# A change to a kernel

A Trainium2 kernel in raw Bass. Each change is traced through the code before it is run; then its result is given, and at the end why.

## The inputs

From the reference program:

~~~python
D_MODEL = 1024
BATCH = 1
SEQ = 256
DEPTH = 2
DEC_BATCH = 1
DEC_SEQ = 32
PAST_LEN = 128
CHUNK = 64
Q_BLOCK = 128
HEAD_DIM = 64
ROPE_THETA = 10000.0
N_HEADS_A = 4
N_KV_A = 2
WINDOW_A = 128
N_HEADS_B = 4
N_IDX_HEADS = 4
IDX_DIM = 64
TOPK_MAX = 256
N_HEADS_C = 4
N_HEADS_D = 4
Q_LORA = 256
KV_LORA = 128
NOPE_DIM = 64
ROPE_DIM = 32
V_DIM_D = 64
D_MIX = (N_HEADS_A + N_HEADS_B + N_HEADS_C) * HEAD_DIM + N_HEADS_D * V_DIM_D
D_FF = 2816
DN_ALPHA = (2 * DEPTH) ** 0.25
DN_BETA = (8 * DEPTH) ** -0.25
LN_EPS = 1e-5
RMS_EPS = 1e-6
IN_SPLITS = (
    N_HEADS_A * HEAD_DIM, N_KV_A * HEAD_DIM, N_KV_A * HEAD_DIM,
    N_HEADS_B * HEAD_DIM, HEAD_DIM, HEAD_DIM,
    N_IDX_HEADS * IDX_DIM, IDX_DIM, N_IDX_HEADS,
    N_HEADS_C * HEAD_DIM, N_HEADS_C * HEAD_DIM, N_HEADS_C * HEAD_DIM,
    Q_LORA, KV_LORA, ROPE_DIM,
)
D_IN = sum(IN_SPLITS)
kernel_name = 'hybrid_streaming_encoder_step'
_drawn_inputs = setup_inputs
def setup_inputs(seed: int = 0) -> dict:
    key = jax.random.key(seed)
    ks = jax.random.split(key, 24)
    def nrm(k, shape, scale):
        return jax.random.normal(k, shape, jnp.float32) * scale
    win = min(WINDOW_A, PAST_LEN)
    return {
        'x_prompt': nrm(ks[0], (BATCH, SEQ, D_MODEL), 1.0),
        'x_sample': nrm(ks[1], (DEC_BATCH, DEC_SEQ, D_MODEL), 1.0),
        'cache_a_k': nrm(ks[2], (DEPTH, DEC_BATCH, win, N_KV_A, HEAD_DIM), 1.0),
        'cache_a_v': nrm(ks[3], (DEPTH, DEC_BATCH, win, N_KV_A, HEAD_DIM), 1.0),
        'cache_b_k': nrm(ks[4], (DEPTH, DEC_BATCH, PAST_LEN, HEAD_DIM), 1.0),
        'cache_b_v': nrm(ks[5], (DEPTH, DEC_BATCH, PAST_LEN, HEAD_DIM), 1.0),
        'cache_b_kidx': nrm(ks[6], (DEPTH, DEC_BATCH, PAST_LEN, IDX_DIM), 1.0),
        'cache_c_k': nrm(ks[7], (DEPTH, DEC_BATCH, PAST_LEN, N_HEADS_C, HEAD_DIM), 1.0),
        'cache_c_v': nrm(ks[8], (DEPTH, DEC_BATCH, PAST_LEN, N_HEADS_C, HEAD_DIM), 1.0),
        'cache_d_ckv': nrm(ks[9], (DEPTH, DEC_BATCH, PAST_LEN, KV_LORA), 1.0),
        'cache_d_krope': nrm(ks[10], (DEPTH, DEC_BATCH, PAST_LEN, ROPE_DIM), 1.0),
        'ln_g': 1.0 + nrm(ks[11], (DEPTH, 3, D_MODEL), 0.02),
        'ln_b': nrm(ks[12], (DEPTH, 3, D_MODEL), 0.02),
        'ffn_gate': nrm(ks[13], (DEPTH, 2, D_MODEL, D_FF), D_MODEL ** -0.5),
        'ffn_up': nrm(ks[14], (DEPTH, 2, D_MODEL, D_FF), D_MODEL ** -0.5),
        'ffn_down': nrm(ks[15], (DEPTH, 2, D_FF, D_MODEL), DN_BETA * D_FF ** -0.5),
        'w_in': nrm(ks[16], (DEPTH, D_MODEL, D_IN), D_MODEL ** -0.5),
        'attn_sinks': nrm(ks[17], (DEPTH, N_HEADS_A), 0.5),
        'g_cq': 1.0 + nrm(ks[18], (DEPTH, Q_LORA), 0.02),
        'g_ckv': 1.0 + nrm(ks[19], (DEPTH, KV_LORA), 0.02),
        'w_uq': nrm(ks[20], (DEPTH, Q_LORA, N_HEADS_D * (NOPE_DIM + ROPE_DIM)), Q_LORA ** -0.5),
        'w_ukv': nrm(ks[21], (DEPTH, KV_LORA, N_HEADS_D * (NOPE_DIM + V_DIM_D)), KV_LORA ** -0.5),
        'w_o': nrm(ks[22], (DEPTH, D_MIX, D_MODEL), DN_BETA * D_MIX ** -0.5),
    }
def setup_inputs(seed=0):
    import zlib
    import numpy as np
    out = dict(_drawn_inputs(seed))
    spreads = {}
    factors = {'cache_c_k': 4.801,
     'cache_d_krope': 3.36,
     'attn_sinks': 54.134,
     'g_cq': 8.0,
     'g_ckv': 2.867}
    for name, (base, spread) in spreads.items():
        noise = np.random.default_rng([zlib.crc32(name.encode()), seed]).standard_normal(out[name].shape)
        drawn = base * np.exp(spread * noise) if base else spread * noise
        out[name] = __import__('jax').numpy.asarray(drawn.astype(out[name].dtype))
    for name, factor in factors.items():
        out[name] = (out[name] * factor).astype(out[name].dtype)
    return out
~~~

## The kernel

This version passes the check below. Parts that the changes do not touch are left out, as marked.

~~~python
from contextlib import ExitStack
import concourse.bass as bass
from concourse import mybir
ALU = mybir.AluOpType
ACT = mybir.ActivationFunctionType
F32 = mybir.dt.float32
F32R = mybir.dt.float32r
BF16 = mybir.dt.bfloat16
AX_X = mybir.AxisListType.X
P = 128
DEPTH = 2
D_MODEL, D_FF = 1024, 2816
SEQ, DEC, PAST = 256, 32, 128
TOK = SEQ + DEC
KEYS = TOK + PAST
SKEYS = PAST + DEC
KD = D_MODEL // P
KF = D_FF // P
HD = 64
Q_LORA, KV_LORA, ROPE_D = 256, 128, 32
V_A, V_B, V_C, W_I = 0, 128, 192, 448
V_TOK = 452
TOPK_PROMPT, TOPK_SAMPLE = min(256, SEQ // 4), min(256, SKEYS // 4)
DN_ALPHA = (2 * DEPTH) ** 0.25
LN_EPS, RMS_EPS = 1e-5, 1e-6
HIDE = -1e30
TAKEN = -3e38
CH = 2048
GU_CHUNKS = KF
DOWN_SPLIT = (8, 8, 6)
DOWN_CHUNKS = 4 * len(DOWN_SPLIT)
FFN_CHUNKS = GU_CHUNKS + DOWN_CHUNKS
TM_CHUNKS, FM_CHUNKS = 2, 9
MIX_CHUNKS = TM_CHUNKS + FM_CHUNKS + 1
WO_CHUNKS = 4
FFN0_AT, MIX_AT = 0, FFN_CHUNKS
# ... lines 37 to 46 stand in the diff
def chunk_width(local):
    for at in (FFN0_AT, FFN1_AT):
        if at + GU_CHUNKS <= local < at + FFN_CHUNKS:
            return DOWN_SPLIT[(local - at - GU_CHUNKS) % 3] * 256
    if MIX_AT <= local < MIX_AT + TM_CHUNKS:
        return 4 * V_TOK
    if local == MIX_AT + TM_CHUNKS + 7:
        return 8 * P
    if local == WO_AT - 1:
# ... lines 56 to 67 left out
def encoder_program(nc, weights, x_in, ln_gb, rms_g, sinks, k_cache, v_cache, tables, mats, masks,
                    out_y, out_k, out_ka, out_v, out_vs, out_va):
    ctx = ExitStack()
    with ctx:
# ... lines 72 to 82 left out
        raw, _ = sb("raw", [P, NRAW, CH])
        w_high, _ = sb("w_high", [P, NSPLIT, CH], F32R)
        w_low, _ = sb("w_low", [P, NSPLIT, CH], F32R)
        hT, _ = sb("hT", [P, KD, TOK])
        x_high, _ = sb("x_high", [P, KD, TOK], F32R)
        x_low, _ = sb("x_low", [P, KD, TOK], F32R)
        z_at = at[0]
        z, _ = sb("z", [P, KD, TOK])
# ... lines 91 to 93 left out
        tab, _ = sb("tab", [P, 2, 2, TOK])
        mat, _ = sb("mat", [P, 5, P])
        msk, _ = sb("msk", [P, 1024], BF16)
        gb, _ = sb("gb", [P, DEPTH, 3, 2, KD])
        rg, _ = sb("rg", [P, DEPTH, 3])
        snk, _ = sb("snk", [P, DEPTH, 9])
        eps, _ = sb("eps", [P, 1])
        c_z, _ = sb("c_z", [P, 1792], offset=at[0])
        zsq, _ = sb("zsq", [P, 2, TOK])
        zsum, _ = sb("zsum", [P, 2, TOK])
        zsqsum, _ = sb("zsqsum", [P, 2, TOK])
        msq, _ = sb("msq", [P, TOK])
        var, _ = sb("var", [P, TOK])
        rstd, _ = sb("rstd", [P, TOK])
# ... lines 108 to 117 left out
        qd, _ = sb("qd", [96, 4, TOK], offset=e)
        cq_x, e = sb("cq_x", [P, 2, TOK], offset=e)
# ... lines 120 to 140 left out
        ps = ctx.enter_context(nc.psum_tensor("ps", [P, 8, 512], F32))
        swap_r, swap_a, ident, ones, later = (mat[:, i, :] for i in range(5))
        m_blk0, m_a1, m_c1 = msk[:, 0:128], msk[:, 128:384], msk[:, 384:640]
        m_strict, id_bf = msk[:, 640:896], msk[:, 896:1024]
        zeros_bf, _ = sb("zeros_bf", [P, 160], BF16, offset=max(ends))
        rep_bf, _ = sb("rep_bf", [32, P], BF16, offset=max(ends) + 320)
        def sem(name):
            return ctx.enter_context(nc.semaphore(name))
# ... lines 149 to 155 left out
        high_ready = sem("high_ready")
        low_ready = sem("low_ready")
        chunk_used = sem("chunk_used")
        x_high_ready, x_low_ready = sem("x_high_ready"), sem("x_low_ready")
        h_ready = sem("h_ready")
        silu_ready, gated_ready = sem("silu_ready"), sem("gated_ready")
        hid_high_ready, hid_low_ready = sem("hid_high_ready"), sem("hid_low_ready")
        tile6_ready = sem("tile6_ready")
        z_ready = sem("z_ready")
# ... lines 165 to 171 stand in the diff
        values_copied = sem("values_copied")
        proj_copied = sem("proj_copied")
        swapped = sem("swapped")
        roped = sem("roped")
        latent_squared, latent_summed = sem("latent_squared"), sem("latent_summed")
        latent_rstd_ready, latent_ready = sem("latent_rstd_ready"), sem("latent_ready")
# ... lines 178 to 200 left out
        def gate_bank(t):
            return (0, 6, 4)[t % 3]
        def down_bank(q):
            return (6, 4)[q % 2]
        def by_pool(c):
            return c % LAYER_CHUNKS in POOL_LOW and c > 1
        def landed(c):
            return 16 * (c // NRAW + (c % NRAW > 0))
        def hidden(tensor, t, m):
            if isinstance(m, int):
                return tensor[:, t, :]
# ... lines 212 to 217 stand in the diff
        block = ctx.enter_context(nc.Block())
        @block.sync
        def _(sp):
            def load(l, local, m):
                c = l * LAYER_CHUNKS + local
# ... lines 223 to 225 left out
                if c >= NRAW:
                    sp.wait_ge(low_ready, TURN * m + (c - NRAW + 1))
# ... lines 228 to 242 left out
            for pair in range(4):
                sp.wait_ge(h_ready, KD * (3 * DEPTH - 1) + 2 * pair + 2)
# ... lines 245 to 247 left out
        def _(pool):
            pool.wait_ge(raw_landed[1], 16)
            for dst, src in ((tab, tables), (mat, mats), (gb, ln_gb), (rg, rms_g), (snk, sinks)):
# ... lines 251 to 254 left out
            links = [0]
            def link(ins):
                links[0] += 1
                ins.then_inc(pool_link, 1)
                pool.wait_ge(pool_link, links[0])
# ... lines 260 to 267 stand in the diff
            def low(l, local):
                c = l * LAYER_CHUNKS + local
                r, wh, wl = chunk(local)
                pool.wait_ge(low_ready, c)
                pool.wait_ge(high_ready, c + 1)
# ... lines 273 to 279 stand in the diff
                pool.wait_ge(values_copied, 3 * (l + 1))
                pool.dma_start(out_v[l], v_tok[:, 0:2, 0:448]).then_inc(stored, 16)
                pool.dma_start(out_vs[l], v_tok[0:32, 2, 0:448]).then_inc(stored, 16)
                pool.wait_ge(cache_landed, 32 * (l + 1))
                pool.dma_start(out_va[l], v_past[32:128, 0:128]).then_inc(stored, 16)
# ... lines 285 to 288 left out
                link(pool.tensor_copy(kd[64:96, :, :], kr))
                pool.dma_start(out_k[l], kT[:, :, 0:TOK]).then_inc(stored, 16)
                pool.dma_start(out_ka[l], kT[:, KA, TOK + 32:KEYS]).then_inc(stored, 16)
                low(l, WO_AT)
                pool.wait_ge(roped, 6 * l + 5)
                pool.wait_ge(low_ready, l * LAYER_CHUNKS + WO_AT + 1)
                for h in range(4):
                    link(pool.tensor_copy(qd[64:96, h, :], qd_rot[32 * h:32 * h + 32, :]))
                pool.sem_inc(d_rotated, 1)
# ... lines 298 to 308 stand in the diff
            def link(mm):
                links[0] += 1
                mm.then_inc(pe_link, 1)
                pe.wait_ge(pe_link, links[0])
            def three(out, wh, wl, xh, xl, first, last):
                pe.matmul(out, wh, xh, start=first, stop=False, skip_group_check=True)
                pe.matmul(out, wh, xl, start=False, stop=False, skip_group_check=True)
                return pe.matmul(out, wl, xh, start=False, stop=last, skip_group_check=True)
            def ffn(l, i):
                f, base = 2 * l + i, (FFN0_AT, FFN1_AT)[i]
                event = 3 * l + (0, 2)[i]
                def gate_up(t, k, m=0):
                    _, wh, wl = (a.rearrange("p (g k n) -> p g k n", g=2, k=KD) for a in chunk(base + t))
                    if l == i == t == 0:
                        if k < 6:
                            pe.wait_ge(first_low, k // 2 + 1)
                        else:
                            pe.wait_ge(low_ready, 1)
                    elif k == 0:
                        pe.wait_ge(low_ready, TURN * m + (l * LAYER_CHUNKS + base + t + 1))
                    if k == 0 and f * KF + t > 2:
                        pe.wait_ge(gated_ready, TURN * m + (f * KF + t - 2))
                    for g in range(2):
                        mm = three(ps[:, gate_bank(t) + g, 0:TOK], wh[:, g, k, :], wl[:, g, k, :],
# ... lines 333 to 346 stand in the diff
                            gate_up(t, k, m)
                for t in range(GU_CHUNKS - ALONE, GU_CHUNKS):
                    for k in range(KD):
                        gate_up(t, k)
                pe.wait_ge(gated_ready, f * KF + GU_CHUNKS - 1)
                for q in range(4):
                    if q > 1:
                        pe.wait_ge(z_ready, 5 * event + q - 1)
                    tile = 0
                    for third, n in enumerate(DOWN_SPLIT):
                        local = base + GU_CHUNKS + 3 * q + third
                        _, wh, wl = (a.rearrange("p (f n) -> p f n", f=n) for a in chunk(local))
                        pe.wait_ge(low_ready, l * LAYER_CHUNKS + local + 1)
# ... lines 360 to 362 left out
                        for j, d in order:
                            if q == 0 and d == 0:
                                pe.wait_ge(hid_low_ready, f * KF + tile + j + 1)
                            mm = three(ps[:, down_bank(q) + d, 0:TOK], wh[:, j, d * P:(d + 1) * P],
                                       wl[:, j, d * P:(d + 1) * P], hid_high[:, tile + j, :], hid_low[:, tile + j, :],
                                       tile + j == 0, tile + j == KF - 1)
                            if q == 3 and third == 2 and d == 0 and j == n - 1:
                                mm.then_inc(tile6_ready, 1)
                        tile += n
                        mm.then_inc(chunk_used, 1)
                stats_most(event)
            def stats_most(n):
                if n == 0:
                    pe.wait_ge(const_landed, 8 * 16)
# ... lines 377 to 386 stand in the diff
                    for _ in range(KEEP_CLOCK):
                        pe.matmul(ps[:, 5, :], id_bf, bcast(m_blk0, 4), start=True, stop=True)
            def swap(l, r):
                pe.wait_ge(proj_copied, FM_CHUNKS * l + ROPE_CHUNKS[r] + 1)
                ge(pe, roped, 6 * l + ROTATION[r])
                for j in range(2):
                    m = swap_r if (r == 2 and j == 0) else swap_a
                    mm = pe.matmul(ps[:, 6 + j, 0:TOK], m, rope_x[:, r % 2, j, :], start=True, stop=True)
                mm.then_inc(swapped, 1)
            def head(h):
                return slice(64 * (h % 2), 64 * (h % 2) + 64)
            def indexer(l, g):
# ... lines 399 to 403 left out
                for half in range(2):
                    for h in (half, half + 2):
                        q, k = qT[head(h), QI + h // 2, :], kT[head(h), KI, :]
                        if g == 0:
                            mm = pe.matmul(ps[:, 4 + h // 2, 256 * half:256 * half + 256], q[:, 128:256], k[:, 0:256],
                                           start=True, stop=True, skip_group_check=True)
                        if g == 1:
                            mm = pe.matmul(ps[:, 4, 128 * h:128 * h + 128], q[:, 0:128], k[:, 0:128],
                                           start=True, stop=True, skip_group_check=True)
                        if g == 1 + h // 2:
# ... lines 414 to 416 left out
                            mm = pe.matmul(ps[0:32, bank, at_ + PAST:at_ + SKEYS], q[:, SEQ:TOK], k[:, SEQ:TOK],
# ... lines 418 to 420 left out
                mm.then_inc(logits_ready, 1)
            def scores(l, s, groups, mask1, mask0, mask_s):
# ... lines 423 to 425 left out
                mm = pe.matmul(ps[:, 5, 0:SKEYS], rep_bf[:, :], mask_s, start=True, stop=False, skip_group_check=True)
                for group in groups:
                    link(mm)
                    last = group is groups[-1]
                    for h, q, k in group:
# ... lines 431 to 436 left out
                        mm = pe.matmul(ps[32 * h:32 * h + 32, 5, PAST:SKEYS], q[:, SEQ:TOK], k[:, SEQ:TOK],
# ... lines 438 to 441 left out
            def transposes(l, s):
                pe.wait_ge(probs_ready, 3 * l + s + 1)
                pr = prob[:, s % 2, :]
                for g in range(4):
# ... lines 446 to 452 left out
                    if g < 3:
                        for h in range(4):
                            src = pr[:, 128 * h:128 * h + 128] if g == 0 else \
                                pr[:, 512 + 256 * h + 128 * (g - 1):512 + 256 * h + 128 * g]
                            mm = pe.transpose(ps[:, bank, 128 * h:128 * h + 128], src, ident)
# ... lines 458 to 468 left out
            def weighted(l, run):
# ... lines 470 to 478 left out
                for h, o in enumerate(outs):
                    v0, v1, _, _ = values(name, h)
# ... lines 481 to 493 left out
                for h, o in enumerate(outs):
                    _, _, vp, vn = values(name, h)
                    past, new = (buffer[0:rows, a + 32 * h:a + 32 * h + 32] for rows, a in ((P, at_), (32, at_ + P)))
                    pe.matmul(o[:, 256:288], vp, past, start=True, stop=False, skip_group_check=True)
                    mm = pe.matmul(o[:, 256:288], vn, new, start=False, stop=True, skip_group_check=True)
                mm.then_inc(weighted_ready, 1)
# ... lines 500 to 506 left out
            def out_projection(l, local, side, bank, rows, tiles=(0, 1)):
                _, wh, wl = (a.rearrange("p (k n) -> p k n", k=4) for a in chunk(local))
                pe.wait_ge(low_ready, l * LAYER_CHUNKS + local + 1)
                names = WO_PARTS[(local - WO_AT) // 2]
                pe.wait_ge(o_low_ready, 4 * l + RUN.index(names[rows[-1] // 2]) + 1)
                for k in rows:
                    x = 2 * WO_ROW[names[k // 2]] + k % 2
                    for d in tiles:
                        c = (2 * side + d) * P
                        mm = three(ps[:, bank + d, 0:TOK], wh[:, k, c:c + P], wl[:, k, c:c + P], x_high[:, x, :],
                                   x_low[:, x, :], k == 0, k == 3)
                return mm
            def c_scores(l):
# ... lines 520 to 525 left out
                mm = pe.matmul(ps[:, 5, 128:256], id_bf, bcast(m_strict[:, 0:32], 4), start=False, stop=False,
                               skip_group_check=True)
                for half, group in enumerate(heads_of(QC, KC, False)):
                    link(mm)
                    for h, q, k in group:
# ... lines 531 to 534 left out
                        pe.matmul(ps[:, 5, 32 * h:32 * h + 32], k[:, TOK:KEYS], q[:, SEQ:TOK],
                                  start=False, stop=(half == 1), skip_group_check=True)
                        mm = pe.matmul(ps[0:32, 5, 128 + 32 * h:160 + 32 * h], k[:, SEQ:TOK], q[:, SEQ:TOK],
                                       start=False, stop=(half == 1), skip_group_check=True)
                mm.then_inc(c_sum_ready, 1)
            def mixer(l):
                event = 3 * l + 1
                for half in range(2):
                    local = MIX_AT + half
                    _, wh, wl = (a.rearrange("p (k n) -> p k n", k=4) for a in chunk(local))
# ... lines 545 to 556 stand in the diff
                    local = MIX_AT + TM_CHUNKS + i
                    tiles = chunk_width(local) // (KD * P)
                    _, wh, wl = (a.rearrange("p (k n) -> p k n", k=KD) for a in chunk(local))
                    pe.wait_ge(low_ready, l * LAYER_CHUNKS + local + 1)
                    if i >= 2:
                        pe.wait_ge(proj_copied, FM_CHUNKS * l + i - 1)
                    for k in range(KD):
                        for j in range(tiles):
                            mm = three(ps[:, 2 * (i % 2) + j, 0:TOK], wh[:, k, j * P:(j + 1) * P],
                                       wl[:, k, j * P:(j + 1) * P], x_high[:, k, :], x_low[:, k, :],
                                       k == 0, k == KD - 1)
                    mm.then_inc(chunk_used, 1)
# ... lines 569 to 575 left out
                    if i == 3 or i == 4:
# ... lines 577 to 579 left out
                        for j in range(2 - r):
                            mm = pe.matmul(ps[:, 6 + r, 0:TOK], ones, zsq[:, j, :] if r == 0 else zsum[:, 0, :],
                                           start=(j == 0), stop=(j == 1 - r))
                        mm.then_inc(latent_summed, 1)
# ... lines 584 to 593 left out
                _, wh, wl = chunk(local)
                uqh, uql = (a[:, 0:768].rearrange("p (k n) -> p k n", k=2) for a in (wh, wl))
                ukh, ukl = (a[:, 768:1280] for a in (wh, wl))
                pe.wait_ge(low_ready, l * LAYER_CHUNKS + local + 1)
# ... lines 598 to 609 left out
                def d_values(bank):
                    for half in range(2):
                        lo, rows = ((0, 128), (128, 128), (256, 32), (288, 128))[2 * (bank - 6) + half]
# ... lines 613 to 619 left out
                for j in range(2):
                    mm = three(ps[:, j, 0:KEYS], ukh[:, j * P:(j + 1) * P], ukl[:, j * P:(j + 1) * P],
# ... lines 622 to 681 left out
        def _(act):
            links = [0]
            def link(ins):
                links[0] += 1
                ins.then_inc(act_link, 1)
                act.wait_ge(act_link, links[0])
            split = [1]
# ... lines 689 to 692 left out
            def high_part(c, m=0):
                r, wh, _ = chunk(c % LAYER_CHUNKS)
                act.wait_ge(raw_landed[c % NRAW], 16 * TURN // NRAW * m + landed(c))
                if c >= NSPLIT:
                    act.wait_ge(chunk_used, TURN * m + (c - NSPLIT + 1))
                act.activation(wh, r, ACT.Copy).then_inc(high_ready, 1)
            def ffn(l, i):
                f, base = 2 * l + i, l * LAYER_CHUNKS + (FFN0_AT, FFN1_AT)[i]
                def high(t, m=0):
                    act.wait_ge(gated_ready, TURN * m + (f * KF + t + 1))
                    act.activation(hidden(hid_high, t, m), gated[:, t % 2, :], ACT.Copy).then_inc(hid_high_ready, 1)
                def silu(t, m=0):
# ... lines 705 to 708 left out
                    act.wait_ge(chunk_used, TURN * m + (base + t + 1))
                    if f * KF + t > 1:
                        act.wait_ge(gated_ready, TURN * m + (f * KF + t - 1))
                    act.activation(silu_g[:, t % 2, :], ps[:, gate_bank(t), 0:TOK], ACT.Silu).then_inc(silu_ready, 1)
# ... lines 713 to 725 left out
                for t in range(GU_CHUNKS - ALONE, GU_CHUNKS):
                    silu(t)
                high(GU_CHUNKS - 1)
                act.preload_act_table_set("natural_log_exp_and_others")
                for q in range(4):
                    for third in range(3):
                        high_until(base + GU_CHUNKS + 3 * q + third + NSPLIT)
                    square(3 * l + (0, 2)[i], q)
            def square(n, q):
                act.wait_ge(z_ready, 5 * n + q + 1)
# ... lines 736 to 757 stand in the diff
                        act.activation(x_high[:, j, :], z[:, j, :], ACT.Identity,
                                       bias=gb[:, l, which, 1, j:j + 1]).then_inc(x_high_ready, 1)
                        if which > 0 and j == 4:
                            act.preload_act_table_set("silu_and_others")
                    high_until((l + (which == 2)) * LAYER_CHUNKS + (MIX_AT, FFN1_AT, FFN0_AT)[which] + NSPLIT)
                for j in range(KD):
                    act.wait_ge(norm_ready, KD * n + j + 1)
                    act.activation(hT[:, j, :], z[:, j, :], ACT.Identity,
                                   bias=gb[:, l, which, 1, j:j + 1]).then_inc(h_ready, 1)
            def softmax(l, s, scale, between=None):
# ... lines 768 to 792 left out
            def mixer(l):
                base = l * LAYER_CHUNKS + MIX_AT
                high_until(base + 1 + NSPLIT)
                act.wait_ge(chunk_used, base + 2)
                for b in range(3):
                    rows = 32 if b == 2 else 128
                    act.activation(v_tok[0:rows, b, :], ps[0:rows, 4 + b, 0:V_TOK], ACT.Copy).then_inc(values_copied, 1)
                for b in range(3):
                    rows = 32 if b == 2 else 128
                    ins = act.activation(w_idx[0:rows, b, :], ps[0:rows, 4 + b, W_I:V_TOK], ACT.Copy, scale=1.0 / 16)
# ... lines 803 to 876 left out
                act.activation(zc, zc, ACT.Exp).then_inc(c_weights_ready, 1)
# ... lines 878 to 889 left out
            for pair in range(4):
                act.wait_ge(first_landed[pair], 16)
                act.activation(first_part(w_high[:, 0, :], pair), first_part(raw[:, 0, :], pair),
                               ACT.Copy).then_inc(first_high if pair < 3 else high_ready, 1)
                act.wait_ge(x_landed[pair], 16)
                for j in (2 * pair, 2 * pair + 1):
                    act.activation(x_high[:, j, :], hT[:, j, :], ACT.Copy).then_inc(x_high_ready, 1)
# ... lines 897 to 904 left out
        def _(dve):
            links = [0]
            def link(ins):
                links[0] += 1
                ins.then_inc(dve_link, 1)
                dve.wait_ge(dve_link, links[0])
            split = [1]
            def low_until(n):
                while split[0] < min(n, DEPTH * LAYER_CHUNKS):
                    c = split[0]
                    if by_pool(c):
                        split[0] += 1
                        continue
                    if by_pool(c - 1):
                        dve.wait_ge(low_ready, c)
                    low_part(c)
                    split[0] += 1
            def low_part(c, m=0):
# ... lines 923 to 928 stand in the diff
                    dve.wait_ge(hid_high_ready, TURN * m + (f * KF + t + 1))
                    dve.tensor_tensor(hidden(hid_low, t, m), gated[:, t % 2, :], hidden(hid_high, t, m).bitcast(F32),
                                      ALU.subtract).then_inc(hid_low_ready, 1)
                def gate(t, m=0):
                    if isinstance(m, int):
                        low_until(base + t + NSPLIT)
                    else:
                        low_part(base + t + NSPLIT - 1, m)
                    dve.wait_ge(silu_ready, TURN * m + (f * KF + t + 1))
                    if f * KF + t > 1:
                        dve.wait_ge(hid_low_ready, TURN * m + (f * KF + t - 1))
                    dve.scalar_tensor_tensor(out=gated[:, t % 2, :], in0=silu_g[:, t % 2, :], scalar=0.5,
                                             in1=ps[:, gate_bank(t) + 1, 0:TOK], op0=ALU.mult, op1=ALU.mult)\
                       .then_inc(gated_ready, 1)
                    if t > 0:
                        low(t - 1, m)
                for t in range(ALONE):
                    gate(t)
                assert split[0] == base + ALONE + NSPLIT - 1
                with dve.Fori(0, TURNS) as m:
                    for t in range(ALONE, ALONE + TURN):
                        gate(t, m)
                split[0] += TURNS * TURN
                for t in range(GU_CHUNKS - ALONE, GU_CHUNKS):
                    gate(t)
# ... lines 954 to 962 stand in the diff
                    dve.wait_ge(part_added, 4 * (n // 3) + q + 1)
                for tiles in ((2 * q, 2),) if q < 3 else ((6, 1), (7, 1)):
                    at_, count = tiles
                    if at_ == 6:
                        dve.wait_ge(tile6_ready, n + 1)
                    elif used is not None:
                        dve.wait_ge(chunk_used, used)
                    zt, out = z[:, at_:at_ + count, :], ps[:, bank + at_ % 2:bank + at_ % 2 + count, 0:TOK]
                    if n % 3 == 1:
                        dve.tensor_tensor(zt, zt, out, ALU.add).then_inc(z_ready, 1)
                    else:
# ... lines 974 to 979 stand in the diff
                if q in (0, 3):
                    return
                dve.wait_ge(z_ready, 5 * n + q + 1)
# ... lines 983 to 988 stand in the diff
                l, which = n // 3, n % 3
                def center(j):
                    dve.scalar_tensor_tensor(out=z[:, j, :], in0=ps[:, 2, 0:TOK], scalar=-1.0 / D_MODEL, in1=z[:, j, :],
                                             op0=ALU.mult, op1=ALU.add).then_inc(centered, 1)
                def scale(j):
                    dve.wait_ge(centered, KD * n + j + 1)
                    dve.scalar_tensor_tensor(out=z[:, j, :], in0=z[:, j, :], scalar=gb[:, l, which, 0, j:j + 1],
                                             in1=rstd[:, :], op0=ALU.mult, op1=ALU.mult).then_inc(norm_ready, 1)
                def low(j):
                    if n == 3 * DEPTH - 1:
                        return
                    dve.wait_ge(x_high_ready, KD * (n + 1) + j + 1)
# ... lines 1001 to 1019 stand in the diff
                kind, tile = ROPE_PAIRS[r]
                both = r == 2
                dst = qT[:, tile:tile + 2, :] if kind == "q" else kT[:, tile:tile + 2, 0:TOK]
                cos, sin = (tab[:, i, :, :] if both else tab[:, i, 1:2, :].to_broadcast([P, 2, TOK]) for i in range(2))
                dve.wait_ge(proj_copied, FM_CHUNKS * l + ROPE_CHUNKS[r] + 1)
                link(dve.tensor_tensor(rope_a[:, :, :], rope_x[:, r % 2, :, :], cos, ALU.mult))
                dve.wait_ge(swapped, 6 * l + ROTATION[r] + 1)
                link(dve.tensor_tensor(rope_b[:, :, :], ps[:, 6:8, 0:TOK], sin, ALU.mult))
                dve.tensor_tensor(dst, rope_a[:, :, :], rope_b[:, :, :], ALU.add).then_inc(roped, 1)
# ... lines 1029 to 1099 left out
            def mixer(l):
                base = l * LAYER_CHUNKS + MIX_AT
                low_until(base + 1 + NSPLIT)
                for i in range(FM_CHUNKS):
# ... lines 1104 to 1110 left out
                    if i == 4:
                        dve.wait_ge(latent_rstd_ready, 2 * l + 1)
                        dve.wait_ge(proj_copied, FM_CHUNKS * l + LATENT_KV + 1)
                        for j in range(2):
                            ins = dve.scalar_tensor_tensor(out=cq_x[:, j, :], in0=cq_x[:, j, :], scalar=rg[:, l, j:j + 1],
                                                           in1=msq[:, :], op0=ALU.mult, op1=ALU.mult)
                        ins.then_inc(latent_ready, 1)
                    if i == 5:
                        dve.wait_ge(latent_rstd_ready, 2 * l + 2)
                        dve.scalar_tensor_tensor(out=kT[:, CKV, 0:TOK], in0=kT[:, CKV, 0:TOK], scalar=rg[:, l, 2:3],
                                                 in1=var[:, :], op0=ALU.mult, op1=ALU.mult).then_inc(latent_ready, 1)
                    if i == 6:
                        dve.wait_ge(latent_high_ready, 2 * l + 1)
                        dve.tensor_tensor(cq_low[:, :, :], cq_x[:, :, :], cq_high[:, :, :].bitcast(F32),
                                          ALU.subtract).then_inc(latent_low_ready, 1)
                        dve.wait_ge(latent_high_ready, 2 * l + 2)
                        dve.tensor_tensor(ckv_low[:, :], kT[:, CKV, :], ckv_high[:, :].bitcast(F32),
                                          ALU.subtract).then_inc(latent_low_ready, 1)
# ... lines 1129 to 1135 left out
                dve.tensor_tensor(qd_rot[:, :], rope_a[:, 0, :], rope_b[:, 0, :], ALU.add).then_inc(roped, 1)
                dve.wait_ge(c_log_ready, l + 1)
                dve.scalar_tensor_tensor(out=prob[:, 1, :], in0=c_z[:, :], scalar=0.0, in1=prob[:, 1, :],
                                         op0=ALU.max, op1=ALU.add).then_inc(softplus_ready, 1)
# ... lines 1140 to 1142 left out
                dve.scalar_tensor_tensor(out=c_z[:, :], in0=flat, scalar=-1.0, in1=c_z[:, :],
                                         op0=ALU.mult, op1=ALU.add).then_inc(c_log_weights_ready, 1)
# ... lines 1145 to 1152 left out
                copy_t(l, 1)
                largest(l, 2, 0.125)
                out_low(l, 2)
                part(l, 2)
                divide(l, 2)
# ... lines 1158 to 1170 stand in the diff
                else:
                    dve.wait_ge(chunk_used, l * LAYER_CHUNKS + WO_AT + q // 2 + 1)
                dve.wait_ge(roped, 6 * (l + 1))
                bank = (6, 0, 0, 6)[q]
                dve.scalar_tensor_tensor(out=z[:, 2 * q:2 * q + 2, :], in0=hT[:, 2 * q:2 * q + 2, :], scalar=DN_ALPHA,
                                         in1=ps[:, bank:bank + 2, 0:TOK], op0=ALU.mult, op1=ALU.add)\
# ... lines 1177 to 1179 left out
            for j in range(KD):
                if j % 2 == 0:
# ... lines 1182 to 1184 left out
                    else:
                        dve.wait_ge(high_ready, 1)
                    dve.tensor_tensor(first_part(w_low[:, 0, :], pair), first_part(raw[:, 0, :], pair),
                                      first_part(w_high[:, 0, :], pair).bitcast(F32),
                                      ALU.subtract).then_inc(first_low if pair < 3 else low_ready, 1)
                dve.wait_ge(x_high_ready, j + 1)
                dve.tensor_tensor(x_low[:, j, :], hT[:, j, :], x_high[:, j, :].bitcast(F32),
                                  ALU.subtract).then_inc(x_low_ready, 1)
# ... lines 1193 to 1217 left out
        for i, base in enumerate((FFN0_AT, FFN1_AT)):
# ... lines 1219 to 1229 left out
        for half in range(2):
# ... lines 1231 to 1249 left out
    for which, half in ((0, 16), (1, 32)):
# ... lines 1251 to 1277 left out
    ins = {k: np.asarray(v) for k, v in inputs.items()}
# ... lines 1279 to 1281 left out
    gb = np.stack([ins["ln_g"], ins["ln_b"]], 2).reshape(DEPTH, 3, 2, KD, P).transpose(4, 0, 1, 2, 3)
# ... lines 1283 to 1316 left out
    return tuple(np.ascontiguousarray(a) for a in res)
~~~

## The check

Each version is built for the chip and then run in the instruction-level simulator with its race detector on. The run must end, and the outputs must be finite and agree with the reference within bounds. A version can fail by a data race, a semaphore race, a deadlock, NaN or inf, wrong values, a read of memory that it has not written, or a refusal by the build. The simulator fills memory that was never written with NaN and refuses most reads of bytes that still belong to an earlier tile.

## Change 1, to the kernel above

~~~diff
--- before.py
+++ after.py
@@ -37,10 +37,10 @@
 WO_AT = MIX_AT + MIX_CHUNKS
 FFN1_AT = WO_AT + WO_CHUNKS
 LAYER_CHUNKS = FFN1_AT + FFN_CHUNKS
-POOL_LOW = (1, MIX_AT + 1, *range(WO_AT, FFN1_AT + 2))
+POOL_LOW = tuple(range(WO_AT, FFN1_AT + 1))
 NRAW, NSPLIT = 3, 3
 TURN, ALONE = 6, 2
-KEEP_CLOCK = 16
+KEEP_CLOCK = 8
 TURNS = (GU_CHUNKS - 2 * ALONE) // TURN
 assert TURNS * TURN + 2 * ALONE == GU_CHUNKS and TURN % NRAW == 0 and TURN % NSPLIT == 0
 assert LAYER_CHUNKS % NRAW == 0 and LAYER_CHUNKS % NSPLIT == 0
@@ -165,8 +165,8 @@
         zsq_ready = sem("zsq_ready")
         zsq_added = sem("zsq_added")
         zsum_ready, zsqsum_ready = sem("zsum_ready"), sem("zsqsum_ready")
-        stat_ready = sem("stat_ready")
-        msq_ready, var_ready = sem("msq_ready"), sem("var_ready")
+        mean_ready, stat_ready = sem("mean_ready"), sem("stat_ready")
+        msq_ready = sem("msq_ready")
         rstd_ready = sem("rstd_ready")
         centered, norm_ready = sem("centered"), sem("norm_ready")
         values_copied = sem("values_copied")
@@ -212,6 +212,8 @@
             return tensor[:, bass.ds(TURN * m + t, 1), :].rearrange("p o n -> p (o n)")
         def t_bank(s, g):
             return g if s == 2 else g % 2
+        def squares(n, q):
+            return (cq_x if n % 3 == 1 and q == 2 else zsq)[:, :, :]
         def chunk(local):
             n = chunk_width(local)
             return raw[:, local % NRAW, 0:n], w_high[:, local % NSPLIT, 0:n], w_low[:, local % NSPLIT, 0:n]
@@ -260,8 +262,11 @@
             def square_sums(n):
                 for q in (1, 2):
                     pool.wait_ge(zsq_ready, 5 * n + q + 1)
-                    pool.tensor_tensor(zsqsum[:, :, :], zsqsum[:, :, :], zsq[:, :, :], ALU.add).then_inc(zsq_added, 1)
+                    pool.tensor_tensor(zsqsum[:, :, :], zsqsum[:, :, :], squares(n, q), ALU.add).then_inc(zsq_added, 1)
                     pool.wait_ge(zsq_added, 2 * n + q)
+                if n % 3 == 1:
+                    pool.tensor_tensor(zsqsum[:, 0, :], zsqsum[:, 0, :], zsqsum[:, 1, :], ALU.add).then_inc(zsqsum_ready, 1)
+                    return
                 link(pool.tensor_tensor(zsqsum[:, 0, :], zsqsum[:, 0, :], zsqsum[:, 1, :], ALU.add))
                 pool.wait_ge(zsq_ready, 5 * n + 4)
                 pool.tensor_tensor(zsqsum[:, 0, :], zsqsum[:, 0, :], zsq[:, 0, :], ALU.add).then_inc(zsqsum_ready, 1)
@@ -273,7 +278,6 @@
                 pool.tensor_tensor(wl, r, wh.bitcast(F32), ALU.subtract).then_inc(low_ready, 1)
             for l in range(DEPTH):
                 square_sums(3 * l)
-                low(l, MIX_AT + 1)
                 pool.wait_ge(chunk_used, l * LAYER_CHUNKS + FFN_CHUNKS)
                 pool.dma_start(kT[:, :, TOK:KEYS], k_cache[l]).then_inc(cache_landed, 16)
                 pool.dma_start(v_past[:, :], v_cache[l]).then_inc(cache_landed, 16)
@@ -298,11 +302,8 @@
                 for local in range(WO_AT + 1, FFN1_AT + 1):
                     low(l, local)
                 square_sums(3 * l + 1)
-                low(l, FFN1_AT + 1)
                 pool.wait_ge(stored, 5 * 16 * (l + 1))
                 square_sums(3 * l + 2)
-                if l < DEPTH - 1:
-                    low(l + 1, FFN0_AT + 1)
         @block.tensor
         def _(pe):
             links = [0]
@@ -333,14 +334,34 @@
                                    x_high[:, k, :], x_low[:, k, :], k == 0, k == KD - 1)
                     if k == KD - 1:
                         mm.then_inc(chunk_used, 1)
-                for k in range(KD):
+                def first_two(k):
+                    pe.wait_ge(x_high_ready, KD * event + k + 1)
+                    both = []
+                    for t in range(2):
+                        _, wh, wl = (a.rearrange("p (g k n) -> p g k n", g=2, k=KD) for a in chunk(base + t))
+                        if k == 0:
+                            pe.wait_ge(low_ready, l * LAYER_CHUNKS + base + t + 1)
+                            if f * KF + t > 2:
+                                pe.wait_ge(gated_ready, f * KF + t - 2)
+                        for g in range(2):
+                            out = ps[:, gate_bank(t) + g, 0:TOK]
+                            pe.matmul(out, wh[:, g, k, :], x_high[:, k, :], start=(k == 0), stop=False, skip_group_check=True)
+                            pe.matmul(out, wl[:, g, k, :], x_high[:, k, :], start=False, stop=False, skip_group_check=True)
+                            both.append((out, wh[:, g, k, :], g))
                     pe.wait_ge(x_low_ready, KD * event + k + 1)
-                    gate_up(0, k)
-                    if event > 0:
-                        gate_up(1, k)
+                    for out, wh, g in both:
+                        mm = pe.matmul(out, wh, x_low[:, k, :], start=False, stop=(k == KD - 1), skip_group_check=True)
+                        if k == KD - 1 and g == 1:
+                            mm.then_inc(chunk_used, 1)
                 if event == 0:
                     for k in range(KD):
+                        pe.wait_ge(x_low_ready, k + 1)
+                        gate_up(0, k)
+                    for k in range(KD):
                         gate_up(1, k)
+                else:
+                    for k in range(KD):
+                        first_two(k)
                 with pe.Fori(0, TURNS) as m:
                     for t in range(ALONE, ALONE + TURN):
                         for k in range(KD):
@@ -377,10 +398,17 @@
                 pe.wait_ge(zsum_ready, n + 1)
                 pe.matmul(ps[:, 2, 0:TOK], ones, zsum[:, 0, :], start=True, stop=False)
             def stats_rest(n):
-                pe.wait_ge(zsqsum_ready, n + 1)
-                pe.matmul(ps[:, 3, 0:TOK], ones, zsqsum[:, 0, :], start=True, stop=False)
+                if n % 3 == 1:
+                    pe.wait_ge(zsq_ready, 5 * n + 4)
+                    pe.matmul(ps[:, 3, 0:TOK], ones, zsq[:, 0, :], start=True, stop=False)
+                else:
+                    pe.wait_ge(zsqsum_ready, n + 1)
+                    pe.matmul(ps[:, 3, 0:TOK], ones, zsqsum[:, 0, :], start=True, stop=False)
                 pe.wait_ge(z_ready, 5 * (n + 1))
-                pe.matmul(ps[:, 2, 0:TOK], ones, z[:, 7, :], start=False, stop=True)
+                pe.matmul(ps[:, 2, 0:TOK], ones, z[:, 7, :], start=False, stop=True).then_inc(mean_ready, 1)
+                if n % 3 == 1:
+                    pe.wait_ge(zsqsum_ready, n + 1)
+                    pe.matmul(ps[:, 3, 0:TOK], ones, zsqsum[:, 0, :], start=False, stop=False)
                 pe.wait_ge(zsq_ready, 5 * (n + 1))
                 pe.matmul(ps[:, 3, 0:TOK], ones, zsq[:, 1, :], start=False, stop=True).then_inc(stat_ready, 1)
                 if n < 3 * DEPTH - 1:
@@ -545,12 +573,15 @@
                     pe.wait_ge(low_ready, l * LAYER_CHUNKS + local + 1)
                     for kk in range(4):
                         k = 4 * half + kk
+                        blocks = [(ps[0:hi - lo, 4 + b, 0:V_TOK], slice(lo, hi))
+                                  for b, (lo, hi) in enumerate(((0, 128), (128, 256), (256, 288)))]
+                        pe.wait_ge(x_high_ready, KD * event + k + 1)
+                        for out, toks in blocks:
+                            pe.matmul(out, x_high[:, k, toks], wh[:, kk, :], start=(k == 0), stop=False, skip_group_check=True)
+                            pe.matmul(out, x_high[:, k, toks], wl[:, kk, :], start=False, stop=False, skip_group_check=True)
                         pe.wait_ge(x_low_ready, KD * event + k + 1)
-                        for b, (lo, hi) in enumerate(((0, 128), (128, 256), (256, 288))):
-                            out = ps[0:hi - lo, 4 + b, 0:V_TOK]
-                            pe.matmul(out, x_high[:, k, lo:hi], wh[:, kk, :], start=(k == 0), stop=False, skip_group_check=True)
-                            pe.matmul(out, x_low[:, k, lo:hi], wh[:, kk, :], start=False, stop=False, skip_group_check=True)
-                            mm = pe.matmul(out, x_high[:, k, lo:hi], wl[:, kk, :], start=False, stop=(k == KD - 1),
+                        for out, toks in blocks:
+                            mm = pe.matmul(out, x_low[:, k, toks], wh[:, kk, :], start=False, stop=(k == KD - 1),
                                            skip_group_check=True)
                     mm.then_inc(chunk_used, 1)
                 for i in range(FM_CHUNKS):
@@ -736,22 +767,19 @@
                 if q == 0:
                     act.activation(zsqsum[:, :, :], z[:, 0:2, :], ACT.Square).then_inc(zsq_ready, 1)
                 else:
-                    if q == 2:
+                    if q == 2 and n % 3 != 1:
                         act.wait_ge(zsq_added, 2 * n + 1)
                     if q == 3:
-                        act.wait_ge(zsq_added, 2 * n + 2)
+                        act.wait_ge(zsq_added, 2 * n + (1 if n % 3 == 1 else 2))
                         act.activation(zsq[:, 0, :], z[:, 6, :], ACT.Square).then_inc(zsq_ready, 1)
                         act.wait_ge(z_ready, 5 * (n + 1))
                         act.activation(zsq[:, 1, :], z[:, 7, :], ACT.Square).then_inc(zsq_ready, 1)
                         return
-                    act.activation(zsq[:, :, :], z[:, 2 * q:2 * q + 2, :], ACT.Square).then_inc(zsq_ready, 1)
+                    act.activation(squares(n, q), z[:, 2 * q:2 * q + 2, :], ACT.Square).then_inc(zsq_ready, 1)
             def norm(n):
                 l, which = n // 3, n % 3
-                act.wait_ge(stat_ready, n + 1)
-                act.activation(msq[:, :], ps[:, 2, 0:TOK], ACT.Square, scale=1.0 / D_MODEL).then_inc(msq_ready, 1)
-                act.wait_ge(var_ready, n + 1)
-                link(act.activation(rstd[:, :], var[:, :], ACT.Ln))
-                act.activation(rstd[:, :], rstd[:, :], ACT.Exp, scale=-0.5).then_inc(rstd_ready, 1)
+                act.wait_ge(mean_ready, n + 1)
+                act.activation(msq[:, :], ps[:, 2, 0:TOK], ACT.Square, scale=D_MODEL ** -0.5).then_inc(msq_ready, 1)
                 if n < 3 * DEPTH - 1:
                     for j in range(KD):
                         act.wait_ge(norm_ready, KD * n + j + 1)
@@ -923,6 +951,19 @@
                 r, wh, wl = chunk(c % LAYER_CHUNKS)
                 dve.wait_ge(high_ready, TURN * m + (c + 1))
                 dve.tensor_tensor(wl, r, wh.bitcast(F32), ALU.subtract).then_inc(low_ready, 1)
+            def low_half(c, half):
+                if c >= DEPTH * LAYER_CHUNKS:
+                    return
+                assert split[0] == c
+                r, wh, wl = (a.rearrange("p (h n) -> p h n", h=2)[:, half, :] for a in chunk(c % LAYER_CHUNKS))
+                if half == 0:
+                    dve.wait_ge(high_ready, c + 1)
+                if half == 1 and by_pool(c - 1):
+                    dve.wait_ge(low_ready, c)
+                ins = dve.tensor_tensor(wl, r, wh.bitcast(F32), ALU.subtract)
+                if half == 1:
+                    ins.then_inc(low_ready, 1)
+                    split[0] += 1
             def ffn(l, i):
                 f, base = 2 * l + i, l * LAYER_CHUNKS + (FFN0_AT, FFN1_AT)[i]
                 def low(t, m=0):
@@ -954,9 +995,11 @@
                 low(GU_CHUNKS - 1)
                 for q in range(4):
                     for third in range(3):
-                        low_until(base + GU_CHUNKS + 3 * q + third + NSPLIT)
-                    residual(3 * l + (0, 2)[i], q, base + GU_CHUNKS + 3 * q + 3)
-            def residual(n, q, used):
+                        low_until(base + GU_CHUNKS + 3 * q + third + NSPLIT - (q == 3 and third == 2))
+                    if q == 3 and i == 1:
+                        low_half(base + FFN_CHUNKS + 1, 0)
+                    residual(3 * l + (0, 2)[i], q, base + GU_CHUNKS + 3 * q + 3, base + FFN_CHUNKS + 1)
+            def residual(n, q, used, after):
                 ge(dve, h_ready, KD * n)
                 bank = (4, 0, 6, 4)[q] if n % 3 == 1 else down_bank(q)
                 if n % 3 == 1:
@@ -974,6 +1017,8 @@
                         dve.scalar_tensor_tensor(out=zt, in0=hT[:, at_:at_ + count, :], scalar=DN_ALPHA,
                                                  in1=out, op0=ALU.mult, op1=ALU.add).then_inc(z_ready, 1)
                     if at_ == 6:
+                        if n % 3 == 2:
+                            low_half(after, 1)
                         dve.wait_ge(z_ready, 5 * n + 4)
                         dve.tensor_tensor(zsum[:, 0, :], zsum[:, 0, :], z[:, 6, :], ALU.add).then_inc(zsum_ready, 1)
                 zq = z[:, 2 * q:2 * q + 2, :]
@@ -983,6 +1028,8 @@
                 link(dve.tensor_tensor(zsum[:, :, :], z[:, 0:2, :] if q == 1 else zsum[:, :, :], zq, ALU.add))
                 if q == 2:
                     link(dve.tensor_tensor(zsum[:, 0, :], zsum[:, 0, :], zsum[:, 1, :], ALU.add))
+                if n % 3 == 1:
+                    low_half(after, q - 1)
             def norm(n):
                 if n == 0:
                     dve.wait_ge(const_landed, 8 * 16)
@@ -1001,19 +1048,25 @@
                     dve.scalar_tensor_tensor(out=x_low[:, j, :], in0=z[:, j, :], scalar=gb[:, l, which, 1, j:j + 1],
                                              in1=x_high[:, j, :].bitcast(F32), op0=ALU.add,
                                              op1=ALU.subtract).then_inc(x_low_ready, 1)
+                if n == 0:
+                    link(dve.tensor_scalar(gb[:, :, :, 0, :], gb[:, :, :, 0, :], D_MODEL ** 0.5, None, ALU.mult))
+                dve.wait_ge(mean_ready, n + 1)
+                center(0)
                 dve.wait_ge(msq_ready, n + 1)
-                link(dve.scalar_tensor_tensor(out=var[:, :], in0=ps[:, 3, 0:TOK], scalar=1.0 / D_MODEL, in1=msq[:, :],
-                                              op0=ALU.mult, op1=ALU.subtract))
-                dve.tensor_scalar(var[:, :], var[:, :], 0.0, LN_EPS, ALU.max, ALU.add).then_inc(var_ready, 1)
-                center(0)
-                center(1)
+                dve.wait_ge(stat_ready, n + 1)
+                link(dve.scalar_tensor_tensor(out=var[:, :], in0=ps[:, 3, 0:TOK], scalar=D_MODEL * LN_EPS, in1=msq[:, :],
+                                              op0=ALU.add, op1=ALU.subtract))
+                dve.tensor_scalar(rstd[:, :], var[:, :], D_MODEL * LN_EPS, -0.5, ALU.max, ALU.add).then_inc(rstd_ready, 1)
                 dve.wait_ge(rstd_ready, n + 1)
                 scale(0)
+                center(1)
                 scale(1)
                 for j in range(2, KD):
                     center(j)
                     low(j - 2)
                     scale(j)
+                    if which == 0 and j in (4, 5):
+                        low_half(l * LAYER_CHUNKS + MIX_AT + 1, j - 4)
                 low(KD - 2)
                 low(KD - 1)
             def rope(l, r):
@@ -1158,13 +1211,13 @@
                 part(l, 3)
                 copy_t(l, 2)
                 out_low(l, 3)
+                low_until(base + MIX_CHUNKS + WO_CHUNKS + 1)
                 for q in range(4):
                     if q % 2 == 0:
                         dve.wait_ge(wo_ready, 2 * l + q // 2 + 1)
-                        residual(3 * l + 1, q, None)
+                        residual(3 * l + 1, q, None, base + MIX_CHUNKS + WO_CHUNKS + 1)
                     else:
-                        residual(3 * l + 1, q, base + MIX_CHUNKS + 2 + q // 2 + 1)
-                low_until(base + MIX_CHUNKS + 3 + NSPLIT)
+                        residual(3 * l + 1, q, base + MIX_CHUNKS + 2 + q // 2 + 1, base + MIX_CHUNKS + WO_CHUNKS + 1)
             def part(l, q):
                 if q % 2 == 0:
                     dve.wait_ge(part_ready, 2 * l + q // 2 + 1)
~~~

### Trace

1. The diff, hunk by hunk.
- Constants: `POOL_LOW` becomes WO_AT..FFN1_AT; `KEEP_CLOCK` goes from 16 to 8.
- Semaphores: `mean_ready` is added, `var_ready` removed. `squares(n, q)` selects `cq_x` for n%3==1, q=2.
- Pool: `square_sums` reads `squares`, ends early for n%3==1; three `low` calls removed.
- PE: `first_two`, `stats_rest` (banks 2 and 3) and the mixer's token-major loop (banks 4 to 6) are reordered.
- ACT: `square` waits; `norm` loses Ln/Exp and `msq` gets another scale.
- DVE: `low_half`, `residual(..., after)`, `norm` with a new `rstd`, scaled `gb`, earlier `center(0)`.
- Output projection: `low_until` moves before the residuals.

2. Split ownership of low parts. With FFN_CHUNKS = 22+12 = 34, MIX_AT = 34, MIX_CHUNKS = 12, WO_AT = 46, FFN1_AT = 50, Pool owns 46..50. Does every chunk get exactly one low part? Chunk 35 (MIX_AT+1): in ffn the last `low_until` is 0+22+11+3-1 = 35, so `split[0]` stops at 35, and `low_half(l * LAYER_CHUNKS + MIX_AT + 1, j - 4)` takes 35 at j=4 and 5. Chunk 51: `low_until(base + 12 + 4 + 1)` = 51 exclusive, skipping 46..50, then `low_half(after, q - 1)` with after = 51 at q=1 and q=2. The chunk after the layer end: base 50 gives `low_until` up to 85, then halves of 85 = LAYER_CHUNKS+1. The assertion `split[0] == c` holds at each. For the last layer the `c >= DEPTH * LAYER_CHUNKS` return applies.

3. Can `low_half` wait for ever? For 35 it needs `high_ready` 36. ACT's ffn reaches `high_until(base + 36)`, covering 35, before `norm`; that needs chunk 32 used, which is a down chunk of q=3. For 51 it needs chunk 48 used, and q=1 of `residual` waits `base + 12 + 2 + 0 + 1` = 49 uses before. Half 1 waits `low_ready` 51, completed by Pool's `low(l, 50)`, which stands before `square_sums(3 * l + 1)`. No cycle appears in the printed lines.

4. `first_two` for event > 0. At k=0 it waits low 1 and 2, and `gated_ready` f*22+t-2, as `gate_up` did. Four accumulators: banks 0, 1, 6, 7. Each gets high·high with start at k=0, low·high, then high·low with stop at k=7. One `chunk_used` rises per t, at g=1, in order t=0, t=1. The three products match `three`. The mixer's loop makes the same three products per block, with `mm` the last; its count is unchanged.

5. Squares for n%3==1. q=2 goes to `cq_x`, so ACT need not wait for Pool's q=1 read; q=3 overwrites `zsq` after `zsq_added` 2n+1, when Pool's read of `zsq` for q=1 is done. Pool then folds to `zsqsum[:, 0]`; PE sums `zsq[:, 0]`, `zsqsum[:, 0]`, `zsq[:, 1]` in bank 3 with one start and one stop. All of tiles 0..7 are counted once. Whether `cq_x`'s overlay is free then depends on omitted lines.

6. Reads of bank 2 in `norm`. ACT waits `mean_ready` then squares `ps[:, 2]`; DVE waits `mean_ready` then runs `center(0)`, which reads `ps[:, 2]` also, before `dve.wait_ge(msq_ready, n + 1)`. Can these overlap? Nothing orders them. The Trainium skill, on PSUM, states that two engines reading one bank and quadrant at once also raise a collision on the chip. Two reads conflict over no value, and whether this check's race detector reports reads against reads is not settled by the printed lines. This stays as a possible B. The PE's bank-3 work is another bank. `msq` itself must exist before `var`, and both waits precede it.

7. The arithmetic of `norm`. S = sum of z in bank 2, Q = sum of squares in bank 3. `msq` with scale D^-0.5 is S²/D. `var` = Q + D·eps - S²/D = D·(σ² + eps). Then `gb` gain has been multiplied by `D_MODEL ** 0.5` = 32 once at n == 0. So `rstd` must be (D·(σ²+eps))^-0.5 for 32·g·rstd to equal g/sqrt(σ²+eps). The new line is
`dve.tensor_scalar(rstd[:, :], var[:, :], D_MODEL * LN_EPS, -0.5, ALU.max, ALU.add)`.
Question: does anything afterwards take the power? The ops are max with 0.01024, then add of -0.5. ACT's `Ln` and `Exp` with scale=-0.5, which formed the reciprocal root, are removed, and `rstd_ready` is now raised by this very instruction. `scale` multiplies by `rstd[:, :]` directly. So rstd = 1024·σ² - 0.49 roughly, not 1/(32σ).

8. Size of the result, by hand.
- n=0: z = 1.414·x + branch with x of variance 1, so σ² is about 2 or more; rstd ≈ 2050. The output is z·32·2050, about 9e4, instead of order 1.
- n=1: z is at least about 1.414·9e4 = 1.3e5 in spread from the residual; σ² ≈ 1.7e10, D·σ² ≈ 1.7e13. The output is about 1.3e5·32·1.7e13 ≈ 7e19. These fit in fp32.
- FFN1 of layer 0: `w` has scale D^-0.5, so gate and up are about 7e19. `gated` = silu·0.5·up ≈ 2.5e39, above fp32's 3.4e38: inf. Then `hidden(hid_low)` = `gated` - `hid_high` = inf - inf = NaN, and the down matmuls spread it to z.
- Even if these products fell short, n=2 squares a z of at least 1e20, giving 1e40 in `zsq`, again inf.
So the deviation does not stay finite. The large mixer scores may produce inf sooner; the softmax lines are largely omitted.

9. Remaining places. `gb` scaling: the `const_landed` wait precedes it, ACT reads only index 1 of that axis, and `link` orders it before `scale`. `center(1)` now follows `scale(0)`; `centered` counts stay KD·n+2 at `scale(1)`. `tensor_scalar` from SBUF to SBUF with two immediates is a legal form.

10. Weighing. The add in `rstd` is certain on every schedule and every input, first in norm 0, and explodes to inf within layer 0's second FFN. The bank-2 double read of step 6 is only a possible report and depends on the detector. Forecast: the run proceeds and non-finite values appear, so E, with B behind it; a result merely wrong but finite is unlikely given cubic growth per norm.

Verdict before the run: it produces NaN or inf (chance of passing: 2 in 100).

### Result

The version failed with a data race.

~~~text
PsumBankConflict: PSUM bank conflict (core 0): Activation READ(ps) and the earlier DVE READ(ps) both use PSUM bank 2, partitions 0-31, and nothing orders them: the earlier instruction is DVE instruction #102 and engine Activation is only synchronized with DVE instructions through #100.
Prior Instruction I-9104 : DVE TensorScalarPtr wait:S[mean_ready]>=1 out=[dt.float32@z_55_set:[[2304, 128], [1, 288]]] in=[dt.float32@ps_set+1024:[[4096, 128], [1, 288]], -0.0009765625, dt.float32@z_55_set:[[2304, 128], [1, 288]]] op0=AluOpType.mult reverse0=False op1=AluOpType.add reverse1=False apply_transpose=False is_tensor_scalar_addr=False is_scalar_tensor_tensor=True is_tensor_tensor_scan=False negate_second_output=False  update:S[centered]++1
Current Instruction I-7649 : ACT Activation wait:S[mean_ready]>=1 out=[dt.float32@msq_70_set:[[288, 128], [1, 288]]] in=[dt.float32@ps_set+1024:[[4096, 128], [1, 288]], 0, 0.03125, 0] func=ActivationFunctionType.Square  update:S[msq_ready]++1
~~~

## Trying a fix

Step 6 found it: the message's DVE #102 is `center(0)`, its Activation the `msq` square, both after `mean_ready` and unordered on bank 2. The repair puts `center(0)` after `msq_ready`. Step 7's missing -0.5 power in `rstd` is a second fault, mended too.

~~~diff
--- before.py
+++ after.py
@@ -1052,10 +1052,10 @@
                     link(dve.tensor_scalar(gb[:, :, :, 0, :], gb[:, :, :, 0, :], D_MODEL ** 0.5, None, ALU.mult))
                 dve.wait_ge(mean_ready, n + 1)
+                dve.wait_ge(msq_ready, n + 1)
                 center(0)
-                dve.wait_ge(msq_ready, n + 1)
                 dve.wait_ge(stat_ready, n + 1)
                 link(dve.scalar_tensor_tensor(out=var[:, :], in0=ps[:, 3, 0:TOK], scalar=D_MODEL * LN_EPS, in1=msq[:, :],
                                               op0=ALU.add, op1=ALU.subtract))
-                dve.tensor_scalar(rstd[:, :], var[:, :], D_MODEL * LN_EPS, -0.5, ALU.max, ALU.add).then_inc(rstd_ready, 1)
+                dve.tensor_scalar(rstd[:, :], var[:, :], D_MODEL * LN_EPS, -0.5, ALU.max, ALU.pow).then_inc(rstd_ready, 1)
                 dve.wait_ge(rstd_ready, n + 1)
                 scale(0)
~~~

ACT raises `msq_ready` when its read of bank 2 is complete, so no DVE read can overlap it; no count changes and ACT does not wait on `center(0)` before it raises `msq_ready`. The power of -0.5 makes `rstd` match the gain scaled by `D_MODEL ** 0.5`. The risks are that the build refuses the power op and that the `cq_x` overlay or another bank, used by left-out lines, hides a further race. A pass is more likely than not. Chance of passing: 77 in 100.

The patched version was refused by the build.

~~~text
DOES NOT COMPILE: (TensorScalarPtr: I-9109)Source Kernel "kernel:"File "kernel.py",line 1059 [INTERNAL_ERROR] [NCC_IXCG864] ISA check failed
 6# 0x000055E8DC35D59B in bin/walrus_driver
[cut]
~~~

### A second try, on top of the first

The build stopped this version before simulation, so the bank-2 mend is untested; its order still answers the first message. The other half of the patch fell short. The message, cut in its stack list, names TensorScalarPtr I-9109 at line 1059: counted from the diff's hunk, that is the `rstd` line, now ALU.max with ALU.pow, and its ISA check failed. With ALU.add the same line was accepted, so the power is what the check refuses there. The add cannot return: nothing then takes the root that the gain times `D_MODEL ** 0.5` expects. A repair must supply (D·(variance + eps)) to the power -0.5 in accepted instructions. DVE keeps the max, `var_ready` hands `var` to ACT, and the removed `Ln` and `Exp` with scale=-0.5, which passed in the kernel above, give `rstd`.

~~~diff
--- before.py
+++ after.py
@@ -167,5 +167,5 @@
         zsum_ready, zsqsum_ready = sem("zsum_ready"), sem("zsqsum_ready")
         mean_ready, stat_ready = sem("mean_ready"), sem("stat_ready")
-        msq_ready = sem("msq_ready")
+        msq_ready, var_ready = sem("msq_ready"), sem("var_ready")
         rstd_ready = sem("rstd_ready")
         centered, norm_ready = sem("centered"), sem("norm_ready")
@@ -781,4 +781,7 @@
                 act.wait_ge(mean_ready, n + 1)
                 act.activation(msq[:, :], ps[:, 2, 0:TOK], ACT.Square, scale=D_MODEL ** -0.5).then_inc(msq_ready, 1)
+                act.wait_ge(var_ready, n + 1)
+                link(act.activation(rstd[:, :], var[:, :], ACT.Ln))
+                act.activation(rstd[:, :], rstd[:, :], ACT.Exp, scale=-0.5).then_inc(rstd_ready, 1)
                 if n < 3 * DEPTH - 1:
                     for j in range(KD):
@@ -1057,5 +1060,5 @@
                 link(dve.scalar_tensor_tensor(out=var[:, :], in0=ps[:, 3, 0:TOK], scalar=D_MODEL * LN_EPS, in1=msq[:, :],
                                               op0=ALU.add, op1=ALU.subtract))
-                dve.tensor_scalar(rstd[:, :], var[:, :], D_MODEL * LN_EPS, -0.5, ALU.max, ALU.pow).then_inc(rstd_ready, 1)
+                dve.tensor_scalar(var[:, :], var[:, :], D_MODEL * LN_EPS, None, ALU.max).then_inc(var_ready, 1)
                 dve.wait_ge(rstd_ready, n + 1)
                 scale(0)
~~~

`Ln` and `Exp` stood in the passing version, and a `tensor_scalar` with None as second scalar already built for `gb`. ACT waits for `var_ready` n + 1, DVE for `rstd_ready` n + 1; each is raised once per norm, and of what ACT raises in that `norm`, DVE's earlier waits there need only `msq_ready`, which ACT raises before it waits for `var_ready`, so no cycle arises. The floor keeps the logarithm's input positive. What stays open is a race behind the first one, chiefly over `cq_x` or the split chunks. Chance of passing: 85 in 100.

The patched version passed the check.

The run confirms that the patched version orders the bank-2 reads and gives values within bounds; no chip ran it. It cures both faults. It gives up the overlap of `center(0)` with ACT's square and the part of the change that took `Ln` and `Exp` off ACT. No run tested the two mends apart. The build's refusal does not show whether it rejects the power itself or only its pairing with `ALU.max`.

## Why change 1 failed

The deciding rule is in the Trainium skill's page on PSUM: ScalarE and VectorE may not access one bank and quadrant at once, and two reads count. Before the change, `dve.wait_ge(msq_ready, n + 1)` stood ahead of both centers, so ACT's read was complete.

The second fault has a rule of arithmetic: a gain multiplied by `D_MODEL ** 0.5` needs an `rstd` that is the inverse root of D·(variance + eps), and a maximum and a sum take no root.

A chip would be exposed to harm: the page reports error 1004 and mostly wrong data for overlapping ScalarE and VectorE reads.

The trace in hindsight. Step 6 found the exact pair but kept it only as "a possible B". It wrote "Two reads conflict over no value" and left the detector unsettled, although the page it cited counts reads against reads and has colliding readers mostly getting wrong data. The check's printed list does not name bank conflicts, but it says that a race detector is on. With the page's rule, the missing order pointed to B before the run.

Step 10 then ranked the certain `rstd` error above a "possible" report. The missing order is just as certain, since no wait separates the two reads, and it is met in the first `norm`, long before anything could overflow in the second FFN.

Steps 7 and 8 hold on recount: max then add of -0.5 is no power, and about 2e3, 9e4, 7e19 and 2.5e39 follow. No run reached that overflow.

To carry over. When a wait is added, moved or removed, check whether any two of TensorE, ScalarE and VectorE can then touch one PSUM bank and quadrant with nothing to order them, as when one semaphore releases both; a read against a read conflicts as well, and needs an order.
